# A change to a kernel

A Trainium2 kernel in raw Bass. Each change is traced through the code before it is run; then its result is given, and at the end why.

## The inputs

From the reference program:

~~~python
D_MODEL = 1024
BATCH = 1
SEQ = 512
DEPTH = 1
DEC_BATCH = 8
DEC_SEQ = 16
PAST_LEN = 512
CHUNK = 64
Q_BLOCK = 128
A_HEADS = 4
A_DH = D_MODEL // 16
A_DV = 2 * A_DH
A_WIDTH = A_HEADS * A_DV
G_HEADS = 4
G_DK = D_MODEL // 16
G_DV = D_MODEL // 8
G_WIDTH = G_HEADS * G_DV
G_RANK = 16
G_TAU = 16.0
MIX_WIDTH = A_WIDTH + G_WIDTH
SPLIT_SIZES = (A_HEADS * 2 * A_DH, A_HEADS * 2 * A_DH, A_WIDTH, G_HEADS * G_DK, G_HEADS * G_DK, G_WIDTH, G_RANK, G_WIDTH)
IN_WIDTH = 3088
N_GROUPS = 4
EXPERTS_PER_GROUP = 8
N_EXPERTS = N_GROUPS * EXPERTS_PER_GROUP
TOP_K_INNER = 2
D_EXPERT = D_MODEL // 4
EPS = 1e-6
kernel_name = 'hymba_diffattn_gla_hmoe_stream_step'
_drawn_inputs = setup_inputs
def setup_inputs(seed: int = 0) -> dict:
    key = jax.random.key(seed)
    ks = jax.random.split(key, 26)
    f32 = jnp.float32
    def nrm(k, shape, scale):
        return jax.random.normal(k, shape, f32) * scale
    def gain(k, shape):
        return 1.0 + 0.02 * jax.random.normal(k, shape, f32)
    return {
        'x_prompt': nrm(ks[0], (BATCH, SEQ, D_MODEL), 1.0),
        'x_sample': nrm(ks[1], (DEC_BATCH, DEC_SEQ, D_MODEL), 1.0),
        'cache_k': nrm(ks[2], (DEPTH, DEC_BATCH, PAST_LEN, A_HEADS, 2, A_DH), 1.0),
        'cache_v': nrm(ks[3], (DEPTH, DEC_BATCH, PAST_LEN, A_HEADS, A_DV), 1.0),
        'state_gla': nrm(ks[4], (DEPTH, DEC_BATCH, G_HEADS, G_DK, G_DV), 1.0),
        'norm1_gain': gain(ks[5], (DEPTH, D_MODEL)),
        'w_in': nrm(ks[6], (DEPTH, D_MODEL, IN_WIDTH), D_MODEL ** -0.5),
        'a_q_gain': gain(ks[7], (DEPTH, A_DH)),
        'a_k_gain': gain(ks[8], (DEPTH, A_DH)),
        'lambda_q1': nrm(ks[9], (DEPTH, A_DH), 0.1),
        'lambda_k1': nrm(ks[10], (DEPTH, A_DH), 0.1),
        'lambda_q2': nrm(ks[11], (DEPTH, A_DH), 0.1),
        'lambda_k2': nrm(ks[12], (DEPTH, A_DH), 0.1),
        'a_out_gain': gain(ks[13], (DEPTH, A_DV)),
        'w_a2': nrm(ks[14], (DEPTH, G_RANK, G_HEADS * G_DK), G_RANK ** -0.5),
        'b_a': nrm(ks[15], (DEPTH, G_HEADS * G_DK), 0.1),
        'g_out_gain': gain(ks[16], (DEPTH, G_DV)),
        'w_out': nrm(ks[17], (DEPTH, MIX_WIDTH, D_MODEL), MIX_WIDTH ** -0.5),
        'norm2_gain': gain(ks[18], (DEPTH, D_MODEL)),
        'w_group': nrm(ks[19], (DEPTH, D_MODEL, N_GROUPS), D_MODEL ** -0.5),
        'b_group': nrm(ks[20], (DEPTH, N_GROUPS), 0.01),
        'w_erouter': nrm(ks[21], (DEPTH, D_MODEL, N_EXPERTS), D_MODEL ** -0.5),
        'b_erouter': nrm(ks[22], (DEPTH, N_EXPERTS), 0.01),
        'w_gate': nrm(ks[23], (DEPTH, N_EXPERTS, D_MODEL, D_EXPERT), D_MODEL ** -0.5),
        'w_up': nrm(ks[24], (DEPTH, N_EXPERTS, D_MODEL, D_EXPERT), D_MODEL ** -0.5),
        'w_down': nrm(ks[25], (DEPTH, N_EXPERTS, D_EXPERT, D_MODEL), D_EXPERT ** -0.5),
    }
def setup_inputs(seed=0):
    import zlib
    import numpy as np
    out = dict(_drawn_inputs(seed))
    spreads = {}
    factors = {'a_q_gain': 2.796,
     'a_k_gain': 2.78,
     'lambda_q1': 2.744,
     'lambda_k1': 6.165,
     'b_group': 4.62,
     'b_erouter': 5.695}
    for name, (base, spread) in spreads.items():
        noise = np.random.default_rng([zlib.crc32(name.encode()), seed]).standard_normal(out[name].shape)
        drawn = base * np.exp(spread * noise) if base else spread * noise
        out[name] = __import__('jax').numpy.asarray(drawn.astype(out[name].dtype))
    for name, factor in factors.items():
        out[name] = (out[name] * factor).astype(out[name].dtype)
    return out
~~~

## The kernel

This version passes the check below. Parts that the changes do not touch are left out, as marked.

~~~python
from contextlib import ExitStack
import concourse.bass as bass
from concourse import mybir
F32 = mybir.dt.float32
F32R = mybir.dt.float32r
I32 = mybir.dt.int32
U32 = mybir.dt.uint32
ALU = mybir.AluOpType
ACT = mybir.ActivationFunctionType
AX = mybir.AxisListType
P = 128
D = 1024
DC = D // P
NT = 5
NP = 4
CHUNK = 64
NB = 8
Q = 16
PAST = 512
H = 4
DH = 64
DV = 128
RANK = 16
EPS = 1e-6
LAM_INIT = 0.8 - 0.6 * 1.0
NG = 4
EPG = 8
NE = NG * EPG
FE = 256
CAP = 64
PAIRS = NE // 2
ROUNDS = NT * P // CAP
SLOTS = NE * CAP
GU_W = DC * 2 * FE
DN_W = 2 * D
EXP_W = GU_W + DN_W
CW = NT * 512
NEG = -1e30
C_G, C_GV, C_GR, C_K, C_Q, C_V = range(6)
def build(nc, x, cache_kt, cache_v, state, w_main, w_ga, w_a2b, w_out, cols, k_gain, lam, w_r, b_r,
          w_gu, w_dn, y_out, k_out, v_out, sp_out, ss_out, hn_dram, ye_dram):
    ctx = ExitStack()
    with ctx:
        def sb(name, shape, dt=F32):
            return ctx.enter_context(nc.sbuf_tensor(name, shape, dt))
        def sem(name):
            return ctx.enter_context(nc.semaphore(name))
        bank = [ctx.enter_context(nc.psum_tensor(f"bank{i}", [P, 512], F32)) for i in range(8)]
        X = sb("X", [P, NT, D])
        def overlay(name, words):
            with nc.sbuf_tensor(f"{name}_r", [P, words], F32R) as r:
                pass
            return r, sb(name, [P, words])
        Zpad_r, Zpad = overlay("Zpad", EXP_W - 2 * CW + 6 * CW)
        hbuf_r, hbuf = overlay("hbuf", DC * NT * P)
        W_r, W = overlay("W", 8192)
        G_r, G = overlay("G", 8192)
        R0_r, R0 = overlay("R0", EXP_W)
        Z0 = EXP_W - 2 * CW
        def z(c, i, a=0, b=512):
            o = Z0 + c * CW + i * 512
            return Zpad[:, o + a:o + b]
        def zall(c):
            return Zpad[:, Z0 + c * CW:Z0 + (c + 1) * CW]
# ... lines 65 to 72 stand in the diff
        desc = sb("desc", [P, EPG])
        thr = sb("thr", [P, ROUNDS - 1])
        tok_i = sb("tok_i", [P, NT], I32)
        tok = sb("tok", [P, NT])
        bmask = sb("bmask", [P, NB])
        C0 = sb("C0", [P, H * Q])
        C1 = sb("C1", [P, H * Q])
        Cm = sb("Cm", [P, H * Q])
        Cb = sb("Cb", [P, 2, P])
        mA = sb("mA", [P, P])
        mB = sb("mB", [P, CHUNK])
        epsc = sb("epsc", [P, 1])
        colt = sb("colt", [P, 2 * DC + 3])
        g1, g2 = colt[:, 0:DC], colt[:, DC:2 * DC]
        qg, ag, gg = colt[:, 16:17], colt[:, 17:18], colt[:, 18:19]
        ag8 = sb("ag8", [P, 1])
        kg = sb("kg", [P, DH])
        wr = sb("wr", [P, DC, NG + NE])
        br = sb("br", [P, NG + NE])
        ssx = sb("ssx", [P, NT])
        stdx = sb("stdx", [P, NT])
        rx = sb("rx", [P, NT])
        sskq = sb("sskq", [P, 2, NT, 8])
        rkq = sb("rkq", [P, 2, NT, 8])
        lsum = sb("lsum", [P, 2])
        lexp = sb("lexp", [P, 2])
        nlam = sb("nlam", [P, 1])
        em = sb("em", [P, 2, 16])
        gl = sb("gl", [P, 2, 16])
        sso = sb("sso", [P, NT, 8])
        ro = sb("ro", [P, NT, 8])
        junk = sb("junk", [P, DV])
        mx = sb("mx", [P, 2, 2])
        nm = sb("nm", [P, 2, 2])
        es = sb("es", [P, 2, 2])
        ri = sb("ri", [P, 2, 2])
        ss2 = sb("ss2", [P, NT])
        st2 = sb("st2", [P, NT])
        r2 = sb("r2", [P, NT])
        ovf = sb("ovf", [P, 1], I32)
        idx = sb("idx", [P, PAIRS + 1], I32)
        tk = sb("tk", [P, 2, 2, NT])
        dst = sb("dst", [P, PAIRS + 1], I32)
        wk = sb("wk", [P, 2, NT])
        cur = sb("cur", [P, 1])
        hT = G[:, 1024:1024 + DC * NT * P].rearrange("p (c i t) -> p c i t", c=DC, i=NT)
        hL = G_r[:, 1024:1024 + DC * NT * P].rearrange("p (c i t) -> p c i t", c=DC, i=NT)
        hH = hbuf_r[:, :].rearrange("p (c i t) -> p c i t", c=DC, i=NT)
        qT = hbuf[:, 0:H * NT * P].rearrange("p (h t) -> p h t", h=H)
        kT = hbuf[:, H * NT * P:].rearrange("p (h t) -> p h t", h=H)
        mixT = hbuf[:, :].rearrange("p (c t) -> p c t", c=DC)
        xn = [Zpad[:, Z0 + C_Q * CW + k * D:Z0 + C_Q * CW + (k + 1) * D] for k in range(2)]
        xjunk = Zpad[:, Z0 + C_V * CW:Z0 + C_V * CW + D]
# ... lines 126 to 150 left out
        kz = G[:, 6144:8192].rearrange("p (b n) -> p b n", b=NB)
        AT = R0[:, 0:2560].rearrange("p (i h e t) -> p i h e t", i=NT, h=2, e=2)
        qz = R0[:, 2560:4608].rearrange("p (h b t) -> p h b t", h=2, b=NB)
        S = R0[:, 4864:5120].rearrange("p (h v) -> p h v", h=2)
        tmpS = [R0[:, 5120 + k * 512:5632 + k * 512].rearrange("p (b h v) -> p b h v", b=2, h=2) for k in range(2)]
        NER = 3
        E = [[G[:, (2 * k + m) * 512:(2 * k + m + 1) * 512] for m in range(2)] for k in range(NER)]
        PT = [G[:, 3072 + k * 640:3712 + k * 640] for k in range(2)]
        enew = G[:, 4352:5376].rearrange("p (b t) -> p b t", b=NB)
        qbd = G[:, 5376:6400].rearrange("p (b h m q) -> p b h m q", b=NB, h=H, m=2)
        NKV = 5
        Kc = [r.rearrange("p (h t) -> p h t", h=H) for r in
              (W[:, 0:2048], W[:, 4096:6144], R0[:, 0:2048], Zpad[:, 0:2048], R0[:, 4096:6144])]
        Vc = [r.rearrange("p (j n) -> p j n", j=4) for r in
              (W[:, 2048:4096], W[:, 6144:8192], R0[:, 2048:4096], Zpad[:, 2048:4096], Zpad[:, 4096:6144])]
        wo = W[:, :].rearrange("p (c n) -> p c n", c=DC)
        WO_ORDER = (0, 4, 2, 6)
        woL = W_r[:, :].rearrange("p (c n) -> p c n", c=DC)
        KR0 = Z0 + C_K * CW
        woH = {0: [(0, 3 * 512, Zpad_r[:, KR0:KR0 + 3 * 512]), (3 * 512, 512, G_r[:, 11 * 512:12 * 512])],
               4: [(0, 2 * D, R0_r[:, 4 * D:6 * D])], 2: [(0, 2 * D, R0_r[:, 0:2 * D])],
               6: [(0, 2 * D, R0_r[:, 2 * D:4 * D])]}
        def wo_high_of(c0, o):
            for a, n, place in woH[c0]:
                if a <= o < a + n:
                    return place[:, o - a:o - a + 512]
        mixH = G_r[:, 0:DC * NT * P].rearrange("p (c t) -> p c t", c=DC)
        mixL = hbuf_r[:, :].rearrange("p (c t) -> p c t", c=DC)
        hn = [G[:, 6144 + k * D:6144 + (k + 1) * D] for k in range(2)]
        GR0 = Z0 + C_GR * CW
        h2T = [Zpad[:, GR0 + k * D:GR0 + (k + 1) * D].rearrange("p (c t) -> p c t", c=DC) for k in range(2)]
        at = [GR0 + 2048]
        def tmp(n):
            at[0] += n
            assert at[0] <= GR0 + CW
            return Zpad[:, at[0] - n:at[0]]
        NL = NG + NE
        Lg = tmp(NT * NL).rearrange("p (i n) -> p i n", i=NT)
        at[0] = GR0
        gmax = tmp(NT)
        ge = tmp(NT * NG).rearrange("p (i g) -> p i g", i=NT)
        gs = tmp(NT)
        goh = tmp(NT * NG).rearrange("p (i g) -> p i g", i=NT)
        gm2 = tmp(NT)
        egs = tmp(NT * NE).rearrange("p (i g e) -> p i g e", i=NT, g=NG)
        esel = [tmp(NT * EPG).rearrange("p (i e) -> p i e", i=NT) for _ in range(2)]
        oh = [tmp(NT * EPG).rearrange("p (i e) -> p i e", i=NT) for _ in range(2)]
        mk = tmp(2 * NT).rearrange("p (k i) -> p k i", k=2)
        mk2 = tmp(NT)
        dm = tmp(NT)
# ... lines 201 to 206 stand in the diff
        loc = tmp(2 * NT).rearrange("p (k i) -> p k i", k=2)
        qk = tmp(2 * NT).rearrange("p (k i) -> p k i", k=2)
        cmpr = tmp(2 * NT * (ROUNDS - 1)).rearrange("p (m j) -> p m j", m=2 * NT)
        mprod = tmp(2 * NT * NE).rearrange("p (k n) -> p k n", k=2)
        Mp = tmp(4 * NT * PAIRS).rearrange("p (a k i n) -> p a k i n", a=2, k=2, i=NT)
        rmask = tmp(2 * NT).rearrange("p (k i) -> p k i", k=2)
        none = tmp(2 * (PAIRS + 1))
        cnt = tmp(1)
        ovf_f = tmp(1)
        assert at[0] <= GR0 + 2048
# ... lines 217 to 222 stand in the diff
        gu4 = hbuf[:, D:D + GU_W].rearrange("p (c n) -> p c n", c=DC)
        dn4 = G[:, EXP_W:EXP_W + DN_W].rearrange("p (f n) -> p f n", f=2)
        NXS = 2
        xs = [W[:, k * D:(k + 1) * D] for k in range(NXS)]
        xsT = [W[:, (2 + k) * D:(3 + k) * D].rearrange("p (c s) -> p c s", c=DC) for k in range(2)]
        ysb = [W[:, (4 + k) * D:(5 + k) * D] for k in range(2)]
        sil = [W[:, (6 + k) * D:(6 + k) * D + FE] for k in range(2)]
        hs = [W[:, (6 + k) * D + 256:(6 + k) * D + 256 + FE] for k in range(2)]
        hTs = [W[:, (6 + k) * D + 512:(6 + k) * D + 768].rearrange("p (f s) -> p f s", f=2) for k in range(2)]
        NYG = 3
        yg = [R0[:, k * 2 * D:(k + 1) * 2 * D] for k in range(NYG)]
        ld_x = [sem(f"ld_x{i}") for i in range(NT)]
        ld_cols = sem("ld_cols")
        ld_small = sem("ld_small")
        ld_win = [sem(f"ld_win{k}") for k in range(2)]
        ld_state = sem("ld_state")
        ld_k = [sem(f"ld_k{k}") for k in range(NKV)]
        ld_v = [sem(f"ld_v{k}") for k in range(NKV)]
        woH_ready = sem("woH_ready")
        woL_ready = sem("woL_ready")
        mixH_ready = sem("mixH_ready")
        mixL_ready = sem("mixL_ready")
        ld_gu = [sem(f"ld_gu{k}") for k in range(4)]
        ld_dn = [sem(f"ld_dn{k}") for k in range(4)]
        pool_step = sem("pool_step")
        pool_seen = sem("pool_seen")
        consts = sem("consts")
        dve_step = sem("dve_step")
        act_step = sem("act_step")
        ssq1 = sem("ssq1")
        std1 = sem("std1")
        rstd1 = sem("rstd1")
        xn_ready = sem("xn_ready")
        xT_done = sem("xT_done")
        hT_ready = sem("hT_ready")
        ga_done = sem("ga_done")
        wgaH_ready = sem("wgaH_ready")
        wgaL_ready = sem("wgaL_ready")
        gaT_ready = sem("gaT_ready")
        pre_done = sem("pre_done")
        gabs_ready = sem("gabs_ready")
        gln_ready = sem("gln_ready")
        la_ready = sem("la_ready")
        lam_mid = sem("lam_mid")
        lam_exp = sem("lam_exp")
        hH_ready = sem("hH_ready")
        hL_ready = sem("hL_ready")
        wH_ready = sem("wH_ready")
        wL_ready = sem("wL_ready")
        half_done = sem("half_done")
        proj_done = sem("proj_done")
        z_free = sem("z_free")
        kqss_ready = sem("kqss_ready")
        kqstd = sem("kqstd")
        k_ready = sem("k_ready")
        q_ready = sem("q_ready")
        b_done = sem("b_done")
        b_ready = sem("b_ready")
        dec_in = sem("dec_in")
        dec_ready = sem("dec_ready")
        at_zero = sem("at_zero")
        qkT_done = sem("qkT_done")
        kT_ready = sem("kT_ready")
        qT_ready = sem("qT_ready")
        gT_done = sem("gT_done")
        gqk_ready = sem("gqk_ready")
        qz_ready = sem("qz_ready")
        ktok_done = sem("ktok_done")
        ktok_ready = sem("ktok_ready")
        kz_ready = sem("kz_ready")
        sc_done = sem("sc_done")
        AT_ready = sem("AT_ready")
        U_done = sem("U_done")
        U_used = sem("U_used")
        St_ready = sem("St_ready")
        Ss_ready = sem("Ss_ready")
        go_done = sem("go_done")
        go_sq = sem("go_sq")
        go_ready = sem("go_ready")
        silu_ready = sem("silu_ready")
        sp_ready = sem("sp_ready")
        ss_ready = sem("ss_ready")
        st_states = sem("st_states")
        st_kv = sem("st_kv")
        att_zero = sem("att_zero")
        s_done = sem("s_done")
        nm_ready = sem("nm_ready")
        e_ready = sem("e_ready")
        p_ready = sem("p_ready")
# ... lines 312 to 368 left out
        def _(sp):
# ... lines 370 to 435 left out
            with sp.Fori(2, NE // 4) as g:
                experts(0, g)
            sp.wait_ge(ovf_ready, 1)
            with sp.If(sp.value_load(ovf[0:1, 0:1]) > 0):
                with sp.Fori(1, ROUNDS) as r:
                    with sp.Fori(0, NE // 4) as g:
                        experts(r * 8, g)
                for k in range(2):
                    sp.wait_ge(st_y[k], ROUNDS * (PAIRS // 2) * 16)
            for k in range(2):
                sp.wait_ge(st_y[k], PAIRS // 2 * 16)
            sp.wait_ge(dn_done, PAIRS)
# ... lines 448 to 455 left out
        def _(pool):
            n = [0]
            def step(ins):
                n[0] += 1
                ins.then_inc(pool_step, 1)
                pool.wait_ge(pool_step, n[0])
            pool.memset(epsc[:, :], EPS)
            pool.memset(ones[:, :], 1.0)
# ... lines 464 to 468 left out
            pool.memset(strict[:, :], 1.0)
# ... lines 470 to 481 left out
            step(pool.affine_select(out=strict[:, :], in_=strict[:, :], compare_op=ALU.is_gt, fill=0.0,
# ... lines 483 to 516 left out
            pool.wait_ge(ss_ready, 1)
            pool.dma_start(ss_out, S0).then_inc(st_states, 16)
            pool.wait_ge(go_done, NT)
            pool.memset(G[:, 4352:6400], 0.0).then_inc(att_zero, 1)
            pool.memset(Cb[:, :, :], 0.0).then_inc(att_zero, 1)
            for i in range(NT):
                pool.wait_ge(hn_ready, i + 1)
                pool.dma_start(hn_dram[i * P:(i + 1) * P, :], hn[i % 2]).then_inc(st_hn[i % 2], 16)
            pool.wait_ge(out_done, 2 * NT)
            step(pool.memset(W[:, 0:NXS * D], 0.0))
            pool.wait_ge(st_hn[0], 3 * 16)
            pool.wait_ge(st_hn[1], 2 * 16)
            def pairs(r):
                def seen():
                    if not isinstance(r, int):
                        pool.sem_inc(pool_seen, 1)
                def scatter(p):
                    pool.wait_ge(ysb_ready, r * 2 * PAIRS + 2 * (p + 1))
                    seen()
                    pool.indirect_dma_start(
                        out=ye_dram, out_offset=bass.IndirectOffsetOnAxis(ap=dst[:, p:p + 1], axis=0),
                        in_=ysb[p % 2], in_offset=None, bounds_check=2 * NT * P - 1, oob_is_err=False,
                    ).then_inc(st_y[p % 2], 16)
                pool.wait_ge(idx_ready, r + 1)
                seen()
                for p in range(PAIRS + 1):
                    if p >= NXS:
                        pool.wait_ge(xsT_done, r * 2 * (PAIRS + 1) + 2 * (p - NXS + 1))
                        seen()
                    pool.indirect_dma_start(
                        out=xs[p % NXS], out_offset=None, in_=hn_dram,
                        in_offset=bass.IndirectOffsetOnAxis(ap=idx[:, p:p + 1], axis=0),
                        bounds_check=NT * P - 1, oob_is_err=False,
                    ).then_inc(gath[p % NXS], 16)
                    if p >= 3:
                        scatter(p - 3)
                for p in range(PAIRS - 2, PAIRS):
                    scatter(p)
            pairs(0)
            pool.wait_ge(ovf_ready, 1)
            with pool.If(pool.value_load(ovf[0:1, 0:1]) > 0):
                with pool.Fori(1, ROUNDS) as r:
                    pool.wait_ge(xsT_done, r * 2 * (PAIRS + 1))
                    pairs(r)
        @block.scalar
        def _(act):
            n = [0]
            def step(ins):
                n[0] += 1
                ins.then_inc(act_step, 1)
                act.wait_ge(act_step, n[0])
            act.wait_ge(consts, 1)
            act.wait_ge(ld_cols, 16)
            def root(i):
                act.wait_ge(ssq1, i + 1)
                act.activation(stdx[:, i:i + 1], ssx[:, i:i + 1], ACT.Sqrt, bias=epsc[:, 0:1],
                               scale=1.0 / D).then_inc(std1, 1)
            def h_high(i):
                act.wait_ge(hT_ready, 2 * i + 2)
                act.activation(hH[:, :, i, :], hT[:, :, i, :], ACT.Copy).then_inc(hH_ready, 1)
            def w_high(c, k):
                act.wait_ge(ld_win[k], (c + 1) * 16)
                act.activation(wH[k], win[k], ACT.Copy).then_inc(wH_ready, 1)
            root(0)
            for i in range(NT):
                if i + 1 < NT:
                    root(i + 1)
                act.wait_ge(rstd1, i + 1)
                if i >= 2:
                    act.wait_ge(xT_done, 2 * (i - 1))
                act.activation(xn[i % 2], X[:, i, :], ACT.Copy, scale=rx[:, i:i + 1]).then_inc(xn_ready, 1)
                if i >= 1:
                    h_high(i - 1)
                if i == 2:
                    w_high(0, 0)
            for i in range(NT):
                act.nop().then_inc(z_free, 1)
            h_high(NT - 1)
            w_high(0, 1)
            act.wait_ge(ld_small, 6 * 16)
            act.activation(wgaH, wga, ACT.Copy).then_inc(wgaH_ready, 1)
            act.wait_ge(lam_mid, 1)
            act.activation(lexp[:, :], lsum[:, :], ACT.Exp).then_inc(lam_exp, 1)
            def evac(c, n_before, i):
                act.wait_ge(proj_done, n_before + i + 1)
                o = c * CW + (Z0 + i * 512)
                act.activation(Zpad[:, bass.ds(o, 512)], bank[i][:, :], ACT.Copy).then_inc(z_free, 1)
            def chunk(c):
                for i in range(2):
                    evac(c, NT * c, i)
                w_high(c + 1, 0)
                for i in range(2, NT):
                    evac(c, NT * c, i)
                w_high(c + 1, 1)
            chunk(0)
            chunk(1)
            act.wait_ge(gabs_ready, 1)
            step(act.activation(gt, gt, ACT.Exp))
            act.activation(gt, gt, ACT.Ln, bias=1.0).then_inc(gln_ready, 1)
            with act.Fori(2, 4) as c:
                chunk(c)
            chunk(4)
            evac(5, 25, 0)
            act.wait_ge(kqss_ready, 1)
# ... lines 621 to 625 left out
            for k in range(3):
                w = 2 if k < 2 else 1
                act.activation(bT[:, :, 256 * k:256 * k + 128 * w].rearrange("p h (i t) -> p i h t", i=w),
                               bank[5 + k][:, 0:256 * w].rearrange("p (i h t) -> p i h t", i=w, h=2),
                               ACT.Copy).then_inc(b_ready, 1)
# ... lines 631 to 638 left out
            for i in range(NT):
                act.wait_ge(qkT_done, NT + i + 1)
                act.activation(qT[:, :, i * P:(i + 1) * P],
                               bank[(NT + i) % 4][:, :].rearrange("p (h t) -> p h t", h=H),
                               ACT.Copy, scale=qg).then_inc(qT_ready, 1)
            for i in range(NT):
                act.wait_ge(ktok_done, i + 1)
                act.activation(ktok[:, i, :], bank[6 + i % 2][:, 0:256], ACT.Copy).then_inc(ktok_ready, 1)
# ... lines 647 to 669 left out
            def pts(m):
# ... lines 671 to 675 left out
                act.activation(PT[m % 2][:, 0:L], bank[4 + m % 2][:, 0:L], ACT.Copy).then_inc(pt_ready, 1)
# ... lines 677 to 705 left out
            def d_pts(b):
# ... lines 707 to 709 left out
                act.activation(PT[b % 2][:, 0:512], bank[4 + b % 2][:, :], ACT.Copy).then_inc(d_pt_ready, 1)
                act.activation(PT[b % 2][:, 512:640], bank[7][:, 0:P], ACT.Copy).then_inc(d_pt_ready, 1)
            def wo_high(n):
# ... lines 713 to 721 left out
                for a, w, place in woH[c]:
                    ins = act.activation(place, W[:, c * D + a:c * D + a + w], ACT.Copy)
                ins.then_inc(woH_ready, 1)
            def mix_g(i):
                act.wait_ge(mT_done, 2 * i + 2)
                act.activation(mixT[:, H:2 * H, i * P:(i + 1) * P],
                               bank[2 * (i % 2) + 1][:, :].rearrange("p (c t) -> p c t", c=H),
                               ACT.Copy, scale=gg).then_inc(mT_g, 1)
                act.wait_ge(mT_g, i + 1)
                act.wait_ge(mT_a, i + 1)
                act.activation(mixH[:, :, i * P:(i + 1) * P], mixT[:, :, i * P:(i + 1) * P],
                               ACT.Copy).then_inc(mixH_ready, 1)
# ... lines 734 to 755 left out
            for i in range(NT):
# ... lines 757 to 763 left out
                act.activation(hn[i % 2], X[:, i, :], ACT.Copy, scale=r2[:, i:i + 1]).then_inc(hn_ready, 1)
# ... lines 765 to 771 left out
            def hidden(r, g, q):
                act.wait_ge(hT_done, (r * 8 + g) * 2 + q + 1)
                act.activation(hTs[q].rearrange("p f s -> p (f s)"), bank[2 + q][:, 0:FE], ACT.Copy).then_inc(hTs_ready, 1)
            def rows(r, g, q, first):
# ... lines 776 to 778 left out
                for hf in range(2):
                    act.activation(ysb[q][:, hf * 512:(hf + 1) * 512], bank[4 + 2 * q + hf][:, :],
                                   ACT.Copy).then_inc(ysb_ready, 1)
# ... lines 782 to 788 left out
            with act.Fori(1, NE // 4) as g:
                group(0, g)
            act.wait_ge(ovf_ready, 1)
            with act.If(act.value_load(ovf[0:1, 0:1]) > 0):
                with act.Fori(1, ROUNDS) as r:
                    with act.Fori(0, NE // 4) as g:
# ... lines 795 to 800 left out
        def _(dve):
            n = [0]
            def step(ins):
                n[0] += 1
                ins.then_inc(dve_step, 1)
                dve.wait_ge(dve_step, n[0])
# ... lines 807 to 1071 left out
                                                ag8[:, 0:1], None, ALU.mult)
                    ins.then_inc(mT_a, 1)
                dve.wait_ge(mixH_ready, i + 1)
                ts = slice(i * P, (i + 1) * P)
                dve.tensor_tensor(mixL[:, :, ts], mixT[:, :, ts], mixH[:, :, ts].bitcast(F32),
                                  ALU.subtract).then_inc(mixL_ready, 1)
            dve.wait_ge(ostd, 2)
            dve.wait_ge(go_ready, 2 * NT)
            dve.wait_ge(ao_ready, NP)
            dve.reciprocal(ro[:, 0:NP, :], ro[:, 0:NP, :])
            step(dve.reciprocal(ro[:, NP, H:], ro[:, NP, H:]))
            for b in range(NB + 1):
                if b < NB:
                    d_max(b)
                if b >= 1:
                    d_comb(b - 1)
                normed(b)
            wo_low(0)
            wo_low(1)
            mix_a(0)
            wo_low(2)
            wo_low(3)
            ao_out(NP, bank[6])
            dve.wait_ge(ostd, 3)
            dve.wait_ge(ao_ready, NT)
            step(dve.reciprocal(ro[:, NP, 0:H], ro[:, NP, 0:H]))
            normed(2 * NP + 1)
            for i in range(1, NT):
                mix_a(i)
            def h2_out(i):
                for q in range(2):
                    dve.wait_ge(h2_done, 2 * i + q + 1)
                    if i >= 2:
                        dve.wait_ge(lg_done, i - 1)
                    dve.tensor_tensor(h2T[i % 2][:, 4 * q:4 * q + 4, :],
                                      bank[q][:, :].rearrange("p (c t) -> p c t", c=4),
                                      bc(g2[:, 4 * q:4 * q + 4], [P, 4, P]), ALU.mult).then_inc(h2_ready, 1)
            for i in range(NT):
                for hf in range(2):
                    dve.wait_ge(out_done, 2 * i + hf + 1)
                    ins = dve.tensor_tensor(X[:, i, hf * 512:(hf + 1) * 512], X[:, i, hf * 512:(hf + 1) * 512],
                                            bank[4 + 2 * (i % 2) + hf][:, :], ALU.add)
                    ins.then_inc(x2_ready, 1)
                dve.wait_ge(x2_ready, 2 * i + 2)
                if i >= 2:
                    dve.wait_ge(st_hn[i % 2], 16 * (i // 2))
                    dve.wait_ge(h2_done, 2 * (i - 1))
                dve.tensor_tensor_reduce(out=hn[i % 2], in0=X[:, i, :], in1=X[:, i, :], scale=1.0, scalar=0.0,
                                         op0=ALU.mult, op1=ALU.add, accum_out=ss2[:, i:i + 1]).then_inc(ssq2, 1)
                dve.wait_ge(std2, i + 1)
                dve.reciprocal(r2[:, i:i + 1], st2[:, i:i + 1]).then_inc(rstd2, 1)
                h2_out(i)
            step(dve.memset(Rt, 0.0))
            dve.wait_ge(lg_done, NT)
            step(dve.memset(Ms[:, NT * NE:], 0.0))
            step(dve.tensor_tensor(Lg, bank[3][:, 0:NT * NL].rearrange("p (i n) -> p i n", i=NT),
                                   br[:, :].unsqueeze(1).broadcast_to([P, NT, NL]), ALU.add))
            gl4 = Lg[:, :, 0:NG]
            ev = Lg[:, :, NG:NL].rearrange("p i (g e) -> p i g e", g=NG)
            def first_max(val, mxout, ohout, m2, w):
                step(dve.tensor_reduce(mxout, val, AX.X, ALU.max))
                step(dve.tensor_tensor(ohout, val, bc(mxout, [P, NT, w]), ALU.is_equal))
                step(dve.tensor_tensor(ohout, ohout, desc[:, 0:w].unsqueeze(1).broadcast_to([P, NT, w]), ALU.mult))
                step(dve.tensor_reduce(m2, ohout, AX.X, ALU.max))
                step(dve.tensor_tensor(ohout, ohout, bc(m2, [P, NT, w]), ALU.is_equal))
            first_max(gl4, gmax, goh, gm2, NG)
            dve.tensor_tensor(ge, gl4, bc(gmax, [P, NT, NG]), ALU.subtract).then_inc(gexp_in, 1)
            step(dve.tensor_tensor(egs, ev, bc(goh, [P, NT, NG, EPG]), ALU.mult))
            step(dve.tensor_reduce(esel[0], egs.rearrange("p i g e -> p i e g"), AX.X, ALU.add))
            first_max(esel[0], mk[:, 0], oh[0], mk2, EPG)
            step(dve.scalar_tensor_tensor(out=esel[1], in0=oh[0], scalar=NEG, in1=esel[0], op0=ALU.mult, op1=ALU.add))
            first_max(esel[1], mk[:, 1], oh[1], mk2, EPG)
            dve.tensor_tensor(dm, mk[:, 1], mk[:, 0], ALU.subtract).then_inc(gexp_in, 1)
            for k in range(2):
                ins = dve.tensor_tensor(M[:, k], bc(goh, [P, NT, NG, EPG]),
                                        oh[k].unsqueeze(2).broadcast_to([P, NT, NG, EPG]), ALU.mult)
            step(ins)
            Mf = M.rearrange("p k i g e -> p k (i g e)")
            dve.tensor_tensor(Ms[:, 0:NT * NE], Mf[:, 0], Mf[:, 1], ALU.add).then_inc(m_ready, 1)
            dve.wait_ge(gexp_out, 2)
            step(dve.tensor_reduce(gs, ge, AX.X, ALU.add))
            step(dve.scalar_tensor_tensor(out=den, in0=dm, scalar=1.0, in1=gs, op0=ALU.add, op1=ALU.mult))
            step(dve.reciprocal(wk[:, 0, :], den))
            step(dve.tensor_tensor(wk[:, 1, :], wk[:, 0, :], dm, ALU.mult))
            for k in range(2):
                mf = M[:, k].rearrange("p i g (n e) -> p i (g n) e", e=2)
                dve.tensor_reduce(pk[:, k], mf[:, :, :, 1], AX.X, ALU.add)
                ins = dve.tensor_reduce(Mp[:, 1, k], mf, AX.X, ALU.add)
            step(ins)
            for k in range(2):
                ins = dve.tensor_tensor(Mp[:, 0, k], Mp[:, 1, k], bc(tk[:, 0, k, :], [P, NT, PAIRS]), ALU.mult)
            step(ins)
            for k in range(2):
                ins = dve.tensor_tensor(Mp[:, 1, k], Mp[:, 1, k], bc(tk[:, 1, k, :], [P, NT, PAIRS]), ALU.mult)
            step(ins)
            dve.wait_ge(rank_done, 1)
            step(dve.tensor_tensor(mprod, Mf, bank[0][:, 0:NT * NE].unsqueeze(1).broadcast_to([P, 2, NT * NE]),
                                   ALU.mult))
            step(dve.tensor_reduce(rk, mprod.rearrange("p k (i n) -> p k i n", i=NT), AX.X, ALU.add))
            dve.tensor_reduce(cnt, bank[0][:, NT * NE:(NT + 1) * NE], AX.X, ALU.max)
            step(dve.tensor_tensor(cmpr, bc(rk.rearrange("p k i -> p (k i)"), [P, 2 * NT, ROUNDS - 1]),
                                   thr[:, :].unsqueeze(1).broadcast_to([P, 2 * NT, ROUNDS - 1]), ALU.is_ge))
            step(dve.tensor_reduce(rn.rearrange("p k i -> p (k i)"), cmpr, AX.X, ALU.add))
            step(dve.scalar_tensor_tensor(out=loc, in0=rn, scalar=-float(CAP), in1=rk, op0=ALU.mult, op1=ALU.add))
            step(dve.scalar_tensor_tensor(out=qk, in0=pk, scalar=float(CAP), in1=loc, op0=ALU.mult, op1=ALU.add))
            step(dve.tensor_tensor(OH, iota128[:, :].unsqueeze(1).broadcast_to([P, 2 * NT, P]),
                                   bc(qk.rearrange("p k i -> p (k i)"), [P, 2 * NT, P]), ALU.is_equal))
            TS = 4
            def tables(r, later):
# ... lines 1181 to 1183 left out
                if later:
                    for q in range(2):
                        dve.wait_ge(st_y[q], r * (PAIRS // 2 * 16))
                tstep(1, dve.tensor_scalar(rmask, rn, cur[:, 0:1], None, ALU.is_equal))
                tstep(2, dve.tensor_scalar(cur[:, :], cur[:, :], 1.0, None, ALU.add))
                for a in range(2):
                    for k in range(2):
                        ins = dve.tensor_tensor(Rt[:, k, :, a, 0:PAIRS], Mp[:, a, k], bc(rmask[:, k], [P, NT, PAIRS]),
# ... lines 1192 to 1198 left out
                n1 = PAIRS + 1
# ... lines 1200 to 1204 left out
            def xsT_out(r, p, q):
                for hf in range(2):
                    dve.wait_ge(xsT_done, r * 2 * (PAIRS + 1) + 2 * p + hf + 1)
# ... lines 1208 to 1213 left out
            def moe(r, later):
                tables(r, later)
                xsT_out(r, 0, 0)
                with dve.Fori(0, NE // 4) as g:
# ... lines 1218 to 1235 left out
        def _(pe):
# ... lines 1237 to 1367 left out
            def outputs(i):
# ... lines 1369 to 1380 left out
                for h2 in range(2):
                    rows = slice(64 * h2, 64 * h2 + 64)
                    for hp in range(2):
# ... lines 1384 to 1386 left out
                        pe.matmul(o[:, v], AT[:, i, hp, h2, :], z(C_GV, i, h * P, (h + 1) * P), start=True, stop=False,
                                  skip_group_check=True)
                        if i < NP:
                            for j in range(2):
                                if 2 * i + j:
                                    t = i * P + j * CHUNK
                                    ins = pe.matmul(o[64 * j:64 * j + 64, v], qt[rows, hp, t:t + CHUNK],
                                                    St[rows, 2 * i + j, hp, :], start=False, stop=True,
                                                    skip_group_check=True)
                        else:
                            for b in range(NB):
                                ins = pe.matmul(o[:, v], qz[rows, hp, b, :], Ss[rows, b, hp, :], start=False,
                                                stop=(b == NB - 1), skip_group_check=True)
# ... lines 1400 to 1412 left out
            def att_scores(m):
# ... lines 1414 to 1420 left out
                for mm in range(2):
                    rows = slice(64 * mm, 64 * mm + 64)
                    o = bank[2 * (m % 2) + mm]
                    pe.matmul(o[:, 0:L], qT[rows, h, i * P:(i + 1) * P], kT[rows, h, 0:L], start=True, stop=False,
                              skip_group_check=True)
                    ins = pe.matmul(o[:, L - CHUNK:L], mA[rows, :], mB[rows, :], start=False, stop=True,
                                    skip_group_check=True)
# ... lines 1428 to 1487 left out
            def d_pv(b):
                pe.wait_ge(d_pt_ready, 2 * b + 2)
                pe.wait_ge(ld_v[b % NKV], 16 * (b // NKV + 1))
                for j in range(5):
                    for h in range(H):
                        rhs = Vc[b % NKV][:, j, h * P:(h + 1) * P] if j < 4 else z(C_V, NP, h * P, (h + 1) * P)
                        o = j * P + 32 * h
                        ins = pe.matmul(bank[6][32 * h:32 * h + 32, (b // 2) * P:(b // 2 + 1) * P],
                                        PT[b % 2][:, o:o + 32], rhs, start=(b % 2 == 0 and j == 0),
                                        stop=(b % 2 == 1 and j == 4), tile_position=(0, 32 * h), skip_group_check=True)
# ... lines 1498 to 1519 left out
                    pe.wait_ge(o_sq, NT)
                    pe.wait_ge(ao_ready, NT)
                if i >= 2:
                    pe.wait_ge(x2_ready, 2 * (i - 2) + hf + 1)
                out = bank[4 + 2 * (i % 2) + hf][:, :]
                ts, cols = slice(i * P, (i + 1) * P), slice(hf * 512, (hf + 1) * 512)
                for n, c0 in enumerate(WO_ORDER):
                    if i == 0 and hf == 0:
                        pe.wait_ge(woL_ready, n + 1)
                    for j in range(2):
                        wh = wo_high_of(c0, j * D + hf * 512)
                        pe.matmul(out, mixH[:, c0 + j, ts], wh, start=(n == 0 and j == 0), stop=False)
                        pe.matmul(out, mixH[:, c0 + j, ts], woL[:, c0 + j, cols], start=False, stop=False)
                        ins = pe.matmul(out, mixL[:, c0 + j, ts], wh, start=False, stop=(n == 3 and j == 1))
                ins.then_inc(out_done, 1)
            def h2_tr(i):
                pe.wait_ge(hn_ready, i + 1)
                if i == 0:
                    pe.wait_ge(mT_a, NT)
                    pe.wait_ge(mT_g, NT)
                for q in range(2):
                    if i >= 1:
                        pe.wait_ge(h2_ready, 2 * (i - 1) + q + 1)
                    for c in range(4):
                        ins = pe.transpose(bank[q][:, c * P:(c + 1) * P], hn[i % 2][:, (4 * q + c) * P:(4 * q + c + 1) * P],
                                           ident[:, :])
                    ins.then_inc(h2_done, 1)
            def router(i):
                pe.wait_ge(h2_ready, 2 * i + 2)
                for c in range(DC):
                    ins = pe.matmul(bank[3][:, i * NL:(i + 1) * NL], h2T[i % 2][:, c, :], wr[:, c, :],
                                    start=(c == 0), stop=(c == DC - 1))
                ins.then_inc(lg_done, 1)
            mix_tr(0)
            mix_tr(1)
            out_proj(0, 0)
            mix_tr(2)
            out_proj(0, 1)
            mix_tr(3)
            mix_tr(4)
            out_proj(1, 0)
            out_proj(1, 1)
            h2_tr(0)
            for i in range(1, NT):
                if i + 1 < NT:
                    out_proj(i + 1, 0)
                if i == 1:
                    router(0)
                h2_tr(i)
                if i + 1 < NT:
# ... lines 1570 to 1585 stand in the diff
                pe.wait_ge(gath[q], (r * (PAIRS // 2 + 1 - q) + half_p + 1) * 16)
                for hf in range(2):
                    if not (isinstance(p, int) and isinstance(r, int) and p == 0 and r == 0):
                        pe.wait_ge(xsT_ready, (r * (PAIRS + 1) + p) * 2 + hf - 1)
                    for c in range(4):
                        ins = pe.transpose(bank[hf][:, c * P:(c + 1) * P],
                                           xs[q][:, (4 * hf + c) * P:(4 * hf + c + 1) * P], ident[:, :])
                    ins.then_inc(xsT_done, 1)
            def gate_up(r, g, q, early=False):
                wgu = [gu4 if early and j == 0 else egu[2 * q + j] for j in range(2)]
                for j in range(2):
                    pe.wait_ge(ld_gu[2 * q + j], (r * 8 + g + 1) * 16)
                pe.wait_ge(xsT_ready, (r * (PAIRS + 1) + 2 * g + q + 1) * 2)
                for c in range(DC):
                    for j in range(2):
                        ins = pe.matmul(bank[2 + q][CAP * j:CAP * j + CAP, :], xsT[q][:, c, j * CAP:(j + 1) * CAP],
                                        wgu[j][:, c, :], start=(c == 0), stop=(c == DC - 1),
                                        tile_position=(0, CAP * j))
                ins.then_inc(gu_done, 1)
            def hidden_tr(r, g, q):
                pe.wait_ge(h_ready, (r * 8 + g) * 2 + q + 1)
                for f in range(2):
                    ins = pe.transpose(bank[2 + q][:, f * P:(f + 1) * P], hs[q][:, f * P:(f + 1) * P], ident[:, :])
                ins.then_inc(hT_done, 1)
            def down_proj(r, g, q, first, early=False):
                wdn = [dn4 if early and j == 0 else edn[2 * q + j] for j in range(2)]
                pe.wait_ge(hTs_ready, (r * 8 + g) * 2 + q + 1)
                for j in range(2):
                    pe.wait_ge(ld_dn[2 * q + j], (r * 8 + g + 1) * 16)
                if not first:
                    pe.wait_ge(ysb_ready, r * 2 * PAIRS + g * 4 + 2 * q - 2)
                for hf in range(2):
                    for f in range(2):
                        for j in range(2):
                            ins = pe.matmul(bank[4 + 2 * q + hf][CAP * j:CAP * j + CAP, :],
                                            hTs[q][:, f, j * CAP:(j + 1) * CAP],
                                            wdn[j][:, f, hf * 512:(hf + 1) * 512], start=(f == 0),
                                            stop=(f == 1), tile_position=(0, CAP * j))
                ins.then_inc(dn_done, 1)
            def group(r, g, first=False, early=False):
                gate_up(r, g, 0, early)
                xs_tr(r, 2 * g + 1, 1, g)
                hidden_tr(r, g, 0)
                gate_up(r, g, 1)
                down_proj(r, g, 0, first, early)
                xs_tr(r, 2 * g + 2, 0, g + 1)
                hidden_tr(r, g, 1)
                down_proj(r, g, 1, first)
            tables(0)
# ... lines 1635 to 1637 left out
            with pe.Fori(2, NE // 4) as g:
                group(0, g)
            pe.wait_ge(ovf_ready, 1)
            with pe.If(pe.value_load(ovf[0:1, 0:1]) > 0):
                with pe.Fori(1, ROUNDS) as r:
                    tables(r)
                    xs_tr(r, 0, 0, 0)
                    with pe.Fori(0, NE // 4) as g:
# ... lines 1646 to 1648 left out
def kernel(x_prompt, x_sample, cache_k, cache_v, state_gla, norm1_gain, w_in, a_q_gain, a_k_gain,
# ... lines 1650 to 1665 left out
    gu = np.concatenate([wg, wu], 2).reshape(NE, DC, P, 2 * FE).transpose(0, 2, 1, 3)
    ins = {
# ... lines 1668 to 1680 left out
        "w_gu": gu.reshape(NE * P, GU_W),
        "w_dn": wd.reshape(NE, 2, P, D).transpose(0, 2, 1, 3).reshape(NE * P, DN_W),
# ... lines 1683 to 1705 left out
~~~

## The check

Each version is built for the chip and then run in the instruction-level simulator with its race detector on. The run must end, and the outputs must be finite and agree with the reference within bounds. A version can fail by a data race, a semaphore race, a deadlock, NaN or inf, wrong values, a read of memory that it has not written, or a refusal by the build. The simulator fills memory that was never written with NaN and refuses most reads of bytes that still belong to an earlier tile. The race detector takes semaphore waits and drains, with what follows from them, as order. Queue order serves between TensorE's matmuls and transposes, except in the row-tile case below; on another engine it does not order a compute instruction's write after an earlier compute instruction's read, whatever the distance. It also counts as data races, when nothing orders them, two engines on one PSUM bank and 32-partition quadrant, reads included; two matmuls from different row tiles of one tiling mode into one bank and quadrant; and two Pool instructions in which different Q7 cores both read or both write the same 16 partitions, the cores being counted from each operand's start partition. A wait on an engine's compute instruction covers its earlier compute instructions. Most reads of SBUF or PSUM bytes last written under another tensor's name are refused, padding included.

## Change 1, to the kernel above

~~~diff
--- before.py
+++ after.py
@@ -65,8 +65,8 @@
         ident = sb("ident", [P, P])
         tri64 = sb("tri64", [P, P])
         tri16 = sb("tri16", [P, P])
-        strict = sb("strict", [P, P])
-        ones = sb("ones", [P, P])
+        strict_r, strict = overlay("strict", P)
+        ones_r, ones = overlay("ones", P)
         iota128 = sb("iota128", [P, P])
         iota_i = sb("iota_i", [P, P], I32)
         desc_i = sb("desc_i", [P, EPG], I32)
@@ -201,6 +201,7 @@
         den = tmp(NT)
         M = tmp(2 * NT * NE).rearrange("p (k i g e) -> p k i g e", k=2, i=NT, g=NG)
         Ms = tmp((NT + 1) * NE)
+        Ms_r = Zpad_r[:, at[0] - (NT + 1) * NE:at[0]]
         rk = tmp(2 * NT).rearrange("p (k i) -> p k i", k=2)
         pk = tmp(2 * NT).rearrange("p (k i) -> p k i", k=2)
         rn = tmp(2 * NT).rearrange("p (k i) -> p k i", k=2)
@@ -217,6 +218,8 @@
         OH0 = KR0
         Rt = hbuf[:, 0:4 * NT * (PAIRS + 1)].rearrange("p (k i a n) -> p k i a n", k=2, i=NT, a=2)
         OH = Zpad[:, OH0:OH0 + 1280].rearrange("p (n s) -> p n s", n=2 * NT)
+        Rt_r = hbuf_r[:, 0:4 * NT * (PAIRS + 1)].rearrange("p (k i m) -> p k i m", k=2, i=NT)
+        OH_r = Zpad_r[:, OH0:OH0 + 1280].rearrange("p (n s) -> p n s", n=2 * NT)
         ebuf = [R0[:, :], Zpad[:, 0:EXP_W], Zpad[:, Z0 + 6 * CW - EXP_W:], G[:, 0:EXP_W]]
         egu = [e[:, 0:GU_W].rearrange("p (c n) -> p c n", c=DC) for e in ebuf]
         edn = [e[:, GU_W:EXP_W].rearrange("p (f n) -> p f n", f=2) for e in ebuf]
@@ -1570,16 +1573,16 @@
                     out_proj(i + 1, 1)
                 router(i)
             pe.wait_ge(m_ready, 1)
-            pe.matmul(bank[0][:, 0:(NT + 1) * NE], strict[:, :], Ms, start=True, stop=False, skip_group_check=True)
+            pe.matmul(bank[0][:, 0:(NT + 1) * NE], strict_r[:, :], Ms_r, start=True, stop=False,
+                      skip_group_check=True)
             for d in range(1, NT + 1):
-                ins = pe.matmul(bank[0][:, d * NE:(NT + 1) * NE], ones[:, :], Ms[:, 0:(NT + 1 - d) * NE],
+                ins = pe.matmul(bank[0][:, d * NE:(NT + 1) * NE], ones_r[:, :], Ms_r[:, 0:(NT + 1 - d) * NE],
                                 start=False, stop=(d == NT), skip_group_check=True)
             ins.then_inc(rank_done, 1)
             def tables(r):
                 pe.wait_ge(tab_in, r + 1)
                 for m in range(2 * NT):
-                    ins = pe.matmul(bank[0][:, 0:2 * (PAIRS + 1)], OH[:, m, :],
-                                    Rt[:, m // NT, m % NT].rearrange("p a n -> p (a n)"), start=(m == 0),
+                    ins = pe.matmul(bank[0][:, 0:2 * (PAIRS + 1)], OH_r[:, m, :], Rt_r[:, m // NT, m % NT], start=(m == 0),
                                     stop=(m == 2 * NT - 1))
                 ins.then_inc(tab_done, 1)
             def xs_tr(r, p, q, half_p):
~~~

### Trace

Step 1, the hunks.
(a) `strict` and `ones` go from `sb(...)` to `overlay(...)`, giving `strict_r`/`ones_r` (F32R) and `strict`/`ones` (F32).
(b) `Ms_r` is added, a slice of `Zpad_r` at the offset of `Ms`.
(c) `Rt_r` (from `hbuf_r`) and `OH_r` (from `Zpad_r`) are added.
(d) The six rank matmuls into bank 0 take `strict_r`, `ones_r`, `Ms_r`.
(e) The ten matmuls of `tables` into bank 0 take `OH_r`, `Rt_r`.
No semaphore, wait or increment changes.

Step 2, allocation in (a). `overlay` opens `nc.sbuf_tensor(f"{name}_r", [P, words], F32R)`, closes it, then calls `sb(name, [P, words])`. With words = 128, each is 512 bytes per partition, as before. The F32R tensor is freed before the F32 one is taken, so no net space is added. What it yields is two tensors, two names and one address range: `strict_r` and `strict`, `ones_r` and `ones`. `Zpad_r`/`Zpad` and `hbuf_r`/`hbuf` are built the same way.

Step 3, offsets of the new views. `Ms = tmp((NT + 1) * NE)` advances `at[0]` by 6 * 32 = 192 and returns `Zpad[:, at[0]-192:at[0]]`. The `Ms_r` line follows at once, before `rk = tmp(...)`, so it covers exactly those 192 words. `Rt` is 4 * 5 * 17 = 340 words, split k=2, i=5, a=2, n=17; `Rt_r` splits the same 340 as k=2, i=5, m=34, with m = a*17 + n, which is what the removed `rearrange("p a n -> p (a n)")` gave. `OH_r` repeats the `OH` slice, 10 * 128 = 1280 words. No index is wrong.

Step 4, shapes and PSUM. Rank: the first matmul writes columns 0:192; d=1 writes 32:192 from 160 words of `Ms_r`; d=3 writes 96:192 from 96; d=5 writes 160:192 from 32. Widths agree in every trip. `start=True` covers the whole 192 columns first, so the later ones add, as the Trainium skill's PSUM page describes for a first matmul that clears the bits of the bank. Tables: m=0 reads `Rt_r[:, 0, 0]`, m=5 reads `[:, 1, 0]`, m=9 reads `[:, 1, 4]`; output is 34 columns, with `start` at m=0 and `stop` at m=9. Both operands of each matmul are F32R, the pairing also used by `pe.matmul(out, mixH[:, c0 + j, ts], woL[:, c0 + j, cols], ...)`. The geometry is sound.

Step 5, is order still given? The rank matmuls sit behind `pe.wait_ge(m_ready, 1)`, incremented by the DVE add that writes `Ms[:, 0:NT * NE]`. The tail memset `step(dve.memset(Ms[:, NT * NE:], 0.0))` was completed earlier on the DVE. `tables` waits on `tab_in`; the lines that increment it are left out, but the change does not touch them. The bytes accessed are the same as before, so no new race is visible, and bank 0 is used at the same points.

Step 6, would F32R hurt the numbers? `strict`, `ones` and `OH` hold 0 or 1. `Ms` is a sum of two expert masks, small integers. `Rt` holds `Mp` times a mask, and `Mp` is a mask times `tk`. `tk`'s contents are in left-out lines, but the bounds `NT * P - 1` = 639 and `2 * NT * P - 1` = 1279 suggest integers of at most about 11 bits. Whether F32R carries those exactly is not stated by the Trainium skill. This does not close on its own, but nothing printed shows a wrong value.

Step 7, who writes `strict_r` before its first read? Writers in printed code: `pool.memset(strict[:, :], 1.0)` and `pool.affine_select(out=strict[:, :], in_=strict[:, :], ...)`, both through the F32 tensor `strict`. `ones` is written by `pool.memset(ones[:, :], 1.0)`. The new first matmul reads `strict_r[:, :]`, and d=1..5 read `ones_r[:, :]`. No printed line writes either F32R name, and the diff, which introduces both names, adds no writer. The check says that most reads of bytes last written under another tensor's name are refused. The bytes at `strict_r` were last written under `strict`. The question is whether the overlay escapes that rule by sharing an address.

Step 8, how does the rest of the kernel treat its overlays? `act.activation(mixH[:, :, ts-range], mixT...)` writes `G_r`, and PE reads `mixH` from `G_r`. When the DVE needs the same bytes as F32, it does not use `G`; it writes `mixH[:, :, ts].bitcast(F32)`, keeping the name `G_r`. `mixL` is written by `dve.tensor_tensor(mixL[:, :, ts], ...)` under `hbuf_r` and read by PE under `hbuf_r`. `woH` places are written under `Zpad_r`, `G_r`, `R0_r` by `wo_high`. `hH`, written from `hT` by an ACT copy, is under `hbuf_r`. So printed F32R matmul operands with a printed writer were first written under their F32R name. This usage agrees with the stated rule and offers no exemption.

Step 9, the same test for the other operands. `Ms` is written by `dve.tensor_tensor(Ms[:, 0:NT * NE], ...)` and the memset of its tail, under `Zpad`; `Ms_r` reads under `Zpad_r`. `OH` is written by `step(dve.tensor_tensor(OH, iota128..., ALU.is_equal))` under `Zpad`; `OH_r` reads under `Zpad_r`. `Rt` is zeroed by `dve.memset(Rt, 0.0)` and filled by `dve.tensor_tensor(Rt[:, k, :, a, 0:PAIRS], ...)` under `hbuf`; `Rt_r` reads under `hbuf_r`. All five operands cross names, and the diff changes no writer. The earliest crossing is the rank matmul reading `strict_r` and `Ms_r`. It lies on the unconditional path, behind `m_ready`, which is reached before routing tables exist.

Step 10, could the build object sooner? The operands are F32R by declared type, in SBUF, on partitions 0..127, with an F32 output in bank 0, within one bank. The data were never produced by an F32R-typed write, and a builder may check that an F32R operand was rounded by its producer. The Trainium skill does not say so, and no printed line shows such a check. It stays a possible earlier refusal.

Step 11, weighing. Offsets, shapes, order and PSUM use hold. The name crossing at `pe.matmul(bank[0][:, 0:(NT + 1) * NE], strict_r[:, :], Ms_r, ...)` is certain on every schedule and follows from a rule of the check; a builder complaint about unrounded F32R operands is the runner-up, with a pass only if the overlay pair were treated as one tensor. The forecast is a refused read of bytes last written under another tensor's name, at the first rank matmul.

Verdict before the run: it reads memory that it has not written, or goes out of bounds (chance of passing: 10 in 100).

### Result

The version read memory that it had not written, or went out of bounds.

~~~text
RuntimeError: Attempt to read data for sbuf tensor strict_r (id: 20) accessed memory that's potentially conflicting with
  - strict (line 45, 
~~~

## Trying a fix

Steps 7 and 9 found it: the message, cut after "line 45,", names `strict_r` (id 20) as reader over bytes of `strict`. `ones_r`, `Ms_r`, `OH_r` and `Rt_r` repeat it. Each needs a writer under its F32R name; left-out readers of `ones` are likely, so constants are copied.

~~~diff
--- before.py
+++ after.py
@@ -66,6 +66,8 @@
         tri64 = sb("tri64", [P, P])
         tri16 = sb("tri16", [P, P])
-        strict_r, strict = overlay("strict", P)
-        ones_r, ones = overlay("ones", P)
+        strict = sb("strict", [P, P])
+        ones = sb("ones", [P, P])
+        strict_r = sb("strict_r", [P, P], F32R)
+        ones_r = sb("ones_r", [P, P], F32R)
         iota128 = sb("iota128", [P, P])
         iota_i = sb("iota_i", [P, P], I32)
@@ -217,6 +219,6 @@
         assert at[0] <= GR0 + 2048
         OH0 = KR0
-        Rt = hbuf[:, 0:4 * NT * (PAIRS + 1)].rearrange("p (k i a n) -> p k i a n", k=2, i=NT, a=2)
-        OH = Zpad[:, OH0:OH0 + 1280].rearrange("p (n s) -> p n s", n=2 * NT)
+        Rt = hbuf_r[:, 0:4 * NT * (PAIRS + 1)].rearrange("p (k i a n) -> p k i a n", k=2, i=NT, a=2)
+        OH = Zpad_r[:, OH0:OH0 + 1280].rearrange("p (n s) -> p n s", n=2 * NT)
         Rt_r = hbuf_r[:, 0:4 * NT * (PAIRS + 1)].rearrange("p (k i m) -> p k i m", k=2, i=NT)
         OH_r = Zpad_r[:, OH0:OH0 + 1280].rearrange("p (n s) -> p n s", n=2 * NT)
@@ -1125,7 +1127,10 @@
                 dve.reciprocal(r2[:, i:i + 1], st2[:, i:i + 1]).then_inc(rstd2, 1)
                 h2_out(i)
-            step(dve.memset(Rt, 0.0))
+            dve.tensor_copy(strict_r[:, :], strict[:, :])
+            dve.tensor_copy(ones_r[:, :], ones[:, :])
+            step(dve.tensor_scalar(hbuf_r[:, 0:4 * NT * (PAIRS + 1)], X[:, 0, 0:4 * NT * (PAIRS + 1)],
+                                   0.0, None, ALU.mult))
             dve.wait_ge(lg_done, NT)
-            step(dve.memset(Ms[:, NT * NE:], 0.0))
+            step(dve.tensor_scalar(Ms_r[:, NT * NE:], iota128[:, 0:NE], 0.0, None, ALU.mult))
             step(dve.tensor_tensor(Lg, bank[3][:, 0:NT * NL].rearrange("p (i n) -> p i n", i=NT),
                                    br[:, :].unsqueeze(1).broadcast_to([P, NT, NL]), ALU.add))
@@ -1151,5 +1156,5 @@
             step(ins)
             Mf = M.rearrange("p k i g e -> p k (i g e)")
-            dve.tensor_tensor(Ms[:, 0:NT * NE], Mf[:, 0], Mf[:, 1], ALU.add).then_inc(m_ready, 1)
+            dve.tensor_tensor(Ms_r[:, 0:NT * NE], Mf[:, 0], Mf[:, 1], ALU.add).then_inc(m_ready, 1)
             dve.wait_ge(gexp_out, 2)
             step(dve.tensor_reduce(gs, ge, AX.X, ALU.add))
~~~

All five operands now have DVE writers under the names that the matmuls read. The copies follow the Pool constants through `st_hn` and precede the matmuls through `m_ready`. The two tensors add 1024 bytes per partition; printed allocations come to about 202 KiB before that, below 208 KiB. The remaining risks are left-out allocations, a left-out reader of an old view, and rounding of the `tk` values, likely small integers. A pass is likelier than not. Chance of passing: 77 in 100.

The patched version passed the check.

The run confirms that every read operand now has a writer under its own F32R name, and that the outputs agree with the reference; the patched version was not run on a chip. The patch cures the fault. It gives up the shared bytes of `strict` and `ones`, 1024 bytes more per partition, and adds two DVE copies. It also turns two memsets into multiplications by zero, which give zero only where the sources in `X` and `iota128` are finite. Keeping separate F32 constants rests on a guess at left-out readers of `ones`. No hunk was tested alone.

## Why change 1 failed

The deciding rule comes from the check: most reads of bytes last written under another tensor's name are refused. A shared address gives an overlay pair no exemption. Before the change the rank and table matmuls read `strict`, `ones`, `Ms`, `OH` and `Rt` under the names through which the Pool engine and the DVE wrote them.

On a chip the bytes hold the masks and the order is unchanged, so the crossing alone is likely harmless. Whether a TensorE read of F32R operands that no F32R write produced is exact was not run.

The trace in hindsight. Steps 7 and 9 decided it, and both hold. Counts recomputed: 192 words for `Ms`, 340 for `Rt`, 1280 for `OH`, 34 columns in `tables`; all hold. The words "it writes" in step 8 can only mean how the code spells the operand `mixH[:, :, ts].bitcast(F32)`, which is an input that the DVE reads; the write goes to `mixL`. Step 6 guessed at the contents of `tk`, whose lines are left out; step 5 relied on unseen `tab_in` increments. Step 10's doubt about a build refusal is settled for the failing version: the build finished and the read was refused in the run. The patched version produces all five operands through F32R outputs, so its pass does not test that doubt further. It supports step 6's values on the check's inputs only.

To carry over. When an operand is switched to another tensor over the same bytes, find the last instruction that writes those bytes before each read, and see that it writes them under the very tensor name that the read uses, for each operand in turn.
